# A change to a kernel

A Trainium2 kernel in raw Bass. Each change is traced through the code before it is run; then its result is given, and at the end why.

## The inputs

From the reference program:

~~~python
D_MODEL = 1024
BATCH = 1
SEQ = 256
DEPTH = 1
GRID_W = 64
CTX_LEN = 256
N_MIXERS = 2
A_HEADS = 4
A_DK = 128
A_DV = 256
N_DIR = 2
CHUNK = 64
D_FF = 2816
EPS = 1e-6
A_PROJ = 2 * A_HEADS * A_DK + A_HEADS * A_DV + D_MODEL + 2 * N_DIR * A_HEADS
N_A = sum(1 for i in range(DEPTH) if i % N_MIXERS == 0)
N_B = DEPTH - N_A
DEPTH_2 = 2
N_A_LAYERS = DEPTH_2 // 2
N_B_LAYERS = DEPTH_2 - N_A_LAYERS
N_SUBLAYERS = 3
GLA_HEADS = 4
GLA_DK = D_MODEL // 2 // GLA_HEADS
GLA_DV = D_MODEL // GLA_HEADS
GLA_GATE_RANK = 16
GLA_TAU = 16.0
GLA_CHUNK = 64
MLA_HEADS = 8
QK_NOPE = 128
QK_ROPE = 64
V_HEAD = 128
KV_LORA = 256
Q_LORA = 384
ROPE_THETA = 10000.0
Q_BLOCK = 128
MAX_POS_OFFSET = 1024
_drawn_inputs = setup_inputs
def setup_inputs(seed=0):
    out = dict(first_inputs(seed))
    for name, value in second_inputs(seed + 1).items():
        if name != "x":
            out[name + "_2"] = value
    return out
def setup_inputs(seed=0):
    import zlib
    import numpy as np
    out = dict(_drawn_inputs(seed))
    spreads = {}
    factors = {'g_ffn': 3.145,
     'a_head_gain': 5.197,
     'f_b_conv': 8.0,
     'kv_cond_b_2': 8.0,
     'mla_g_q_2': 3.983}
    for name, (base, spread) in spreads.items():
        noise = np.random.default_rng([zlib.crc32(name.encode()), seed]).standard_normal(out[name].shape)
        drawn = base * np.exp(spread * noise) if base else spread * noise
        out[name] = __import__('jax').numpy.asarray(drawn.astype(out[name].dtype))
    for name, factor in factors.items():
        out[name] = (out[name] * factor).astype(out[name].dtype)
    return out
~~~

## The kernel

This version passes the check below. Parts that the changes do not touch are left out, as marked.

~~~python
import concourse.bass as bass
from concourse import mybir
from contextlib import ExitStack
import numpy as np
D, SEQ, FF = 1024, 256, 2816
P = 128
DT = D // P
FT = FF // P
HEADS, DK, DV, CHUNK = 4, 128, 256, 64
MLA_HEADS, ROPE, Q_LORA = 8, 64, 384
EPS = 1e-6
TILES = 16
# ... lines 13 to 49 left out
_names = [("ident", P), ("ones", P), ("sel", 8 * P), ("madd", 4 * SEQ), ("reset", SEQ),
# ... lines 51 to 56 left out
def build(nc, w_stream, m_stream, w_gup, xT, ctxT, c_cols, c_row, c2_row, cols_d, const_d,
          pos_d, out_d):
# ... lines 59 to 62 left out
    with ctx:
# ... lines 64 to 66 left out
        def sem(name):
            if name not in sems:
                sems[name] = ctx.enter_context(nc.semaphore(name))
            return sems[name]
# ... lines 71 to 75 left out
        X = sb("X", [P, 2, D])
# ... lines 77 to 123 left out
        OUT = at("OUT", 52, [P, DT, SEQ])
# ... lines 125 to 172 left out
        banks = ctx.enter_context(nc.psum_tensor("bank", [P, 8, 512], f32))
        bank = [banks[:, b] for b in range(8)]
# ... lines 175 to 181 left out
        ident, ones = cst("ident"), cst("ones")
# ... lines 183 to 216 left out
        def act_first_half(act, c):
# ... lines 218 to 223 left out
            nc.scalar.activation(w_hi(c, 0, HALF), raw[:, c % RAW_SLOTS, 0:HALF], ACT.Copy).then_inc(s_hih, 1)
        def act_second_half(act, c):
            act.wait_ge(s_raw[c % RAW_SLOTS], 16 * (c // RAW_SLOTS + 1))
            nc.scalar.activation(w_hi(c, HALF, CW), raw[:, c % RAW_SLOTS, HALF:], ACT.Copy).then_inc(s_hi, 1)
# ... lines 228 to 236 left out
        def act_split(act, c):
# ... lines 238 to 242 left out
            nc.scalar.activation(w_hi(c, 0, CW), raw[:, c % RAW_SLOTS], ACT.Copy).then_inc(s_hi, 1)
        def act_half_split(act, c, half):
# ... lines 245 to 249 left out
            ins = nc.scalar.activation(w_hi(c, a, b), raw[:, c % RAW_SLOTS, a:b], ACT.Copy)
# ... lines 251 to 259 left out
        def mm(out, lhsT, rhs, start):
            return nc.tensor.matmul(out, lhsT, rhs, start=start, stop=True, skip_group_check=True)
        def mm3(out, c, s, rhi, rlo, start):
            wh, wl = w_hi(c, s * P, (s + 1) * P), w_lo(c, s * P, (s + 1) * P)
            mm(out, wh, rhi, start)
            mm(out, wh, rlo, False)
            return mm(out, wl, rhi, False)
        def mm3w(out, c, w, hi, lo, start):
            wh, wl = w_hi(c, w, w + 512), w_lo(c, w, w + 512)
            mm(out, hi, wh, start)
            mm(out, hi, wl, False)
            return mm(out, lo, wh, False)
        def mm3p(out, c, k, hi, lo, start):
# ... lines 273 to 275 left out
            mm(out, hi, wh, start)
            mm(out, hi, wl, False)
            return mm(out, lo, wh, False)
        def mm_rounded(out, c, s, both, start):
            return mm(out, w_hi(c, s * P, (s + 1) * P), both.rearrange("p a n -> p (a n)"), start)
        def mm_rest(out, c, s, hi):
            return mm(out[:, 0:SEQ], w_lo(c, s * P, (s + 1) * P), hi, False)
# ... lines 283 to 295 left out
        def pe_first_chunks(pe, u0, c):
            def out(n, m):
                return bank[4 + n][:, m * SEQ:(m + 1) * SEQ]
            def high(k, n, m):
                w = w_hi(c + n, (m * DT + k) * P, (m * DT + k + 1) * P)
                mm(out(n, m), w, hhi[:, k], k == 0 and m == 0)
                mm(out(n, m), w, hlo[:, k], False)
            def low(k, n, m):
                return mm(out(n, m), w_lo(c + n, (m * DT + k) * P, (m * DT + k + 1) * P), hhi[:, k], False)
# ... lines 305 to 392 left out
        def act_squares(act, n, src, wait=None, table=True):
# ... lines 394 to 412 left out
        def pe_first_stat(pe):
            pe.wait_ge(s_pair, 1)
            for j in range(2):
                ins = mm(bank[7][:, 0:SEQ], ones, SQF[:, j], j == 0)
# ... lines 417 to 421 left out
        def pe_ctx_stat(pe):
            pe.wait_ge(s_pair, 2)
            for j in range(2):
                ins = mm(stat_bank(N_CTX), ones, SQF[:, j], j == 0)
# ... lines 426 to 428 left out
        def pe_stat(pe, n):
# ... lines 430 to 432 left out
            for j in range(NORMS[n]):
                pe.wait_ge(s_sq, before + j + 1)
                ins = mm(stat_bank(n), ones, sq(n)[:, j], j == 0)
# ... lines 436 to 461 left out
            MODULATED[_name] = _n
            _n += 8 if _name in ("x1", "ctx") else 4 if _name == "kv" else 11
        def dve_modulate(dve, n, A, sh, stage, src, hi=hhi, lo=hlo):
            u0 = U[stage]
            dve.wait_ge(s_rstd, n + 1)
            for j in range(DT + 1):
                if j < DT:
                    if u0 or j >= 3:
                        dve.wait_ge(s_h, u0 + max(j - 2, 0))
                    nc.vector.scalar_tensor_tensor(out=T[:, j % 3], in0=src[:, j], scalar=A(j), in1=rs(n),
                                                   op0=ALU.mult, op1=ALU.mult).then_inc(s_t, 1)
                if j:
                    k = j - 1
                    dve.wait_ge(s_hhi, u0 + k + 1)
                    nc.vector.scalar_tensor_tensor(out=lo[:, k], in0=T[:, k % 3], scalar=sh(k),
                                                   in1=hi[:, k].bitcast(f32), op0=ALU.add,
                                                   op1=ALU.subtract).then_inc(s_h, 1)
        def act_modulate(act, sh, stage, hi=hhi, between=lambda j: None):
            t0 = MODULATED[stage]
            for j in range(DT):
                act.wait_ge(s_t, t0 + j + 1)
                nc.scalar.activation(hi[:, j], T[:, j % 3], ACT.Identity, bias=sh(j)).then_inc(s_hhi, 1)
                between(j)
        U, _n = {}, 0
        for _name in ("x1", "ctx", "lstm_y", "f0", "f1", "gla", "gla_y", "f2", "f3", "kv", "mla", "mla_y", "f4"):
            U[_name] = _n
            _n += 4 if _name == "kv" else 8 if _name in ("x1", "ctx", "lstm_y", "gla_y", "mla_y") else 12
        PIECES = ((0, 2), (2, 4), (4, 6), (6, 8))
        def first_ready(name, k):
            return U[name] + k // 2 + 1
        def second_ready(name, k):
            return U[name] + len(PIECES) + k + 1
        s_rr, s_tw, s_xu = sem("row_rstd"), sem("row_product"), sem("x_rows_updated")
        s_ysq, s_xsq, s_uu = sem("out_rows_squared"), sem("x_half_squared"), sem("half_mean_square")
        s_xg, s_x2 = sem("x_rows_weighted"), sem("x_second_half_squared")
        s_crow, s_cgo = sem("gate_row_loaded"), sem("gate_coefs_ready")
        s_cgt, s_gfin = sem("gate_coefs_turned"), sem("final_gain_row_loaded")
        s_grc, s_gst = sem("gate_rows_copied"), sem("gate_row_stored")
        s_xn, s_tpn = sem("x_rows_normalised"), sem("normalised_transposed")
        POSTS = [s for s in STAGES if s not in PLAIN]
        PRES = [NEXT[s] for s in STAGES if NEXT[s]]
        PRE = {"f0": (24, 32, 2), "f1": (M_COND[0], M_COND[0] + 8, 3), "gla": (M_COND[0] + 24, M_COND[0] + 32, 4),
               "f2": (M_COND[0] + 48, M_COND[0] + 56, 5), "f3": (M_COND[1], M_COND[1] + 8, 6),
               "mla": (M_COND[1] + 24, M_COND[1] + 32, 7), "f4": (M_COND[1] + 48, M_COND[1] + 56, 8),
               "kv": (M_KV, M_KV + 8, 9)}
        XU, _n = {}, 0
        for _s in STAGES:
            XU[_s] = _n
            _n += 8 if _s == "f0" else 4
        OUT_LAST = {"lstm": C_LSTM + 16, "gla": C_GLA + 16, "mla": C_MLA_OUT + 3}
        for _f in range(5):
            OUT_LAST[f"f{_f}"] = C_FFN[_f] + FFN_CHUNKS - 1
        def rn(kind, stage, t):
            return ROW_NORMS.index((kind, stage, t))
        def xrow(t, h):
            return X[:, t, h * 512:(h + 1) * 512]
        KEPT = ("f3", "mla")
        def turned(pre, t, j):
            b, n = (j // 2, j % 2) if t else (((6, 7, 6, 7) if pre in KEPT else (6, 7, 5, 6))[j // 2],
                                              j // 4 * 2 + j % 2)
            return bank[b][:, n * P:(n + 1) * P]
        def bank_turned(t, j):
            return 8 * t + j // 2 * 2 + 2
        def turned_from(pre):
            return 16 * (PRES.index(pre) if pre else len(PRES))
        def pe_pre(pe, pre, t, halves=(0, 1)):
            for half in halves:
                pe.wait_ge(s_xn, 4 * PRES.index(pre) + 2 * t + half + 1)
                for j in range(4 * half, 4 * half + 4):
                    if t == 0 and j == (4 if pre in KEPT else 6):
                        pe.wait_ge(s_t, MODULATED[pre] + 1)
                    if t == 0 and j == 6 and pre in KEPT:
                        pe.wait_ge(s_vt, PRES.index(pre) + 1)
# ... lines 535 to 556 stand in the diff
            dve.wait_ge(s_xsq, OTHERS.index(n) + 1)
            nc.vector.tensor_scalar(uu[:, n:n + 1], ss[:, n, 0:1], 1.0 / D, EPS, ALU.mult, ALU.add).then_inc(s_uu, 1)
        def act_half(act, n):
            alink(act, nc.scalar.activation(uu[:, n:n + 1], ss[:, n, 0:1], ACT.Identity, bias=eps[:, 0:1],
                                            scale=1.0 / D))
        def act_row_rstd(act, n, src, wait, out=False, between=None):
            for h in range(2):
                act.wait_ge(*wait(h))
                ins = nc.scalar.activation(junk, src(h), ACT.Square, accum_out=ss[:, n, h:h + 1])
                if out:
                    ysq[0] += 1
                    ins.then_inc(s_ysq, 1)
                    act.wait_ge(s_ysq, ysq[0])
                    if h == 0:
                        act_half(act, n)
                elif h:
                    alink(act, ins)
                else:
                    ins.then_inc(s_xsq, 1)
                    act.wait_ge(s_xsq, OTHERS.index(n) + 1)
                if h == 0 and between is not None:
                    between()
            if not out:
                act.wait_ge(s_uu, OTHERS.index(n) + 1)
# ... lines 581 to 588 stand in the diff
            for h in range(2):
                act.wait_ge(s_xu, x0 + h + 1)
                ins = nc.scalar.activation(junk, xrow(t, h), ACT.Square, accum_out=ss[:, nf, h:h + 1])
                if h:
                    ins.then_inc(s_x2, 1)
                    act.wait_ge(s_x2, t + 1)
                else:
                    ins.then_inc(s_xsq, 1)
                    act.wait_ge(s_xsq, xs + 1)
                act.wait_ge(s_xg, 2 * t + h + 1)
                ins = nc.scalar.activation(junk, XN[:, h * 512:(h + 1) * 512], ACT.Square,
                                           accum_out=ss[:, np_, h:h + 1])
                if h:
                    alink(act, ins)
                else:
                    ins.then_inc(s_xsq, 1)
                    act.wait_ge(s_xsq, xs + 2)
            act.wait_ge(s_uu, xs + 2)
            alink(act, nc.scalar.activation(rl[:, np_:np_ + 1], ss[:, np_, 1:2], ACT.Ln, bias=uu[:, np_:np_ + 1],
                                            scale=1.0 / D))
            nc.scalar.activation(rr[:, np_:np_ + 1], rl[:, np_:np_ + 1], ACT.Exp, scale=-0.5).then_inc(s_rr, 1)
            alink(act, nc.scalar.activation(rl[:, nf:nf + 1], uu[:, nf:nf + 1], ACT.Ln))
            nc.scalar.activation(rr[:, nf:nf + 1], rl[:, nf:nf + 1], ACT.Exp, scale=-0.5).then_inc(s_rr, 1)
        def act_boundary(act, stage):
            pre = NEXT[stage]
            for t in range(2):
                if stage not in PLAIN:
                    act_row_rstd(act, rn("post", stage, t), lambda h: out_bank(t, h),
                                 lambda h: (s_tw, 4 * STAGES.index(stage) + 3) if t and h == 0
                                 else out_ready(stage, t, h), True,
                                 (lambda: act_half_split(act, DQ, 0) if pre == "mla" else None) if t == 0
                                 else (lambda: act_scaled(act, pre, 0, (0, 1))) if pre
                                 else lambda: act_turned_out(act, 0))
                    if t and pre == "mla":
                        act_half_split(act, DQ, 1)
                    if t and pre:
                        act_scaled(act, pre, 0, (4, 5))
                        act_scaled(act, pre, 0, (6, 7))
                x0 = XU[stage] + 2 * t
                if stage == "f0":
                    act_two_norms(act, t)
                elif pre:
                    act_row_rstd(act, rn("pre", pre, t), lambda h: xrow(t, h), lambda h: (s_xu, x0 + h + 1))
                if pre:
                    if t == 0 and stage in PLAIN:
                        act_scaled(act, pre, 0, (0, 1))
                        act_scaled(act, pre, 0, (4, 5))
                        act_scaled(act, pre, 0, (6, 7))
                elif t:
                    n = rn("post", "f4", 1)
                    act.wait_ge(s_rr, n + 1)
                    nc.scalar.activation(XN[:, 0:P], ident, ACT.Copy, scale=rr[:, n:n + 1]).then_inc(s_dg, 1)
                    act_turned_out(act, 1)
            if pre == "mla":
                act_squares(act, N_KVL, lambda j: halves(4)[j], lambda j: (s_pe, LATENT + 1), False)
            if pre:
                act_scaled(act, pre, 1, range(DT))
        def four(x):
            return x.rearrange("p (a b) -> p a b", a=4)
        def act_scaled(act, name, t, tiles):
            m0, _, q = PRE[name]
            p0 = turned_from("f3" if name == "kv" else name)
            act.wait_ge(s_h, U[name] + (2 if name == "kv" else len(PIECES)) * t)
            for j in tiles:
                act.wait_ge(s_tpn, p0 + bank_turned(t, j))
                ins = nc.scalar.activation(TX[:, j], turned("f3" if name == "kv" else name, t, j), ACT.Identity, bias=mod[:, m0 + j:m0 + j + 1],
                                           scale=coef[:, q, j:j + 1])
                if len(tiles) == DT or j == tiles[-1]:
                    ins.then_inc(s_t, 1)
        def dve_scaled(dve, name, tiles):
            m0, _, q = PRE[name]
            dve.wait_ge(s_tpn, turned_from(name) + bank_turned(0, tiles[-1]))
            for j in tiles:
# ... lines 662 to 674 left out
        def dve_pre(dve, pre, t):
# ... lines 676 to 678 left out
            if p or t:
                dve.wait_ge(s_tpn, 16 * p + 8 * t)
# ... lines 681 to 701 left out
                    nc.vector.tensor_tensor(tok(hlo, k, 1), TX[:, k], tok(hhi, k, 1).bitcast(f32),
                                            ALU.subtract).then_inc(s_h, 1)
        twc = [0]
        def dve_product(dve, stage, t, h):
            si = STAGES.index(stage)
            if t == 0 and h == 0:
                dve.wait_ge(s_crow, 16 * (si + 1))
            if stage in PLAIN or (t, h) == (1, 0):
                dve.wait_ge(*out_ready(stage, t, h))
            else:
                dve.wait_ge(s_ysq, 4 * POSTS.index(stage) + 2 * t + h + 1)
            if t:
                dve.wait_ge(s_xu, XU[stage] + h + 1)
            twc[0] += 1
            nc.vector.tensor_tensor(TW[:, h], out_bank(t, h), crow[:, h * 512:(h + 1) * 512],
                                    ALU.mult).then_inc(s_tw, 1)
        def dve_update(dve, stage, t, behind=lambda h: None):
            if stage == "f0":
                dve.wait_ge(s_gfin, 16)
                dve.wait_ge(s_tpn, 16 * PRES.index("f1") + 8 * t)
            for h in range(2):
                dve.wait_ge(s_tw, twc[0] - 1 + h)
                if stage in PLAIN:
                    nc.vector.tensor_tensor(xrow(t, h), xrow(t, h), TW[:, h], ALU.add).then_inc(s_xu, 1)
                    if stage == "f0":
                        dve.wait_ge(s_xu, XU[stage] + 2 * t + h + 1)
                        nc.vector.tensor_tensor(XN[:, h * 512:(h + 1) * 512], xrow(t, h),
                                                gfin[:, h * 512:(h + 1) * 512], ALU.mult).then_inc(s_xg, 1)
                else:
                    n = rn("post", stage, t)
                    dve.wait_ge(s_rr, n + 1)
                    nc.vector.scalar_tensor_tensor(out=xrow(t, h), in0=TW[:, h], scalar=rr[:, n:n + 1],
                                                   in1=xrow(t, h), op0=ALU.mult, op1=ALU.add).then_inc(s_xu, 1)
                behind(h)
            if stage == "f0":
                nf, np_ = rn("fin", stage, t), rn("pre", "f1", t)
                dve.wait_ge(s_xsq, OTHERS.index(nf) + 1)
                link(dve, nc.vector.tensor_scalar(uu[:, nf:nf + 1], ss[:, nf, 0:1], 1.0 / D, EPS, ALU.mult, ALU.add))
                dve.wait_ge(s_xsq, OTHERS.index(np_) + 1)
                link(dve, nc.vector.tensor_scalar(uu[:, np_:np_ + 1], ss[:, np_, 0:1], 1.0 / D, None, ALU.mult))
                dve.wait_ge(s_x2, t + 1)
                nc.vector.scalar_tensor_tensor(out=uu[:, nf:nf + 1], in0=ss[:, nf, 1:2], scalar=1.0 / D,
                                               in1=uu[:, nf:nf + 1], op0=ALU.mult, op1=ALU.add).then_inc(s_uu, 1)
                dve.wait_ge(s_uu, OTHERS.index(nf) + 1)
                nc.vector.scalar_tensor_tensor(out=uu[:, np_:np_ + 1], in0=uu[:, nf:nf + 1], scalar=EPS,
                                               in1=uu[:, np_:np_ + 1], op0=ALU.mult, op1=ALU.add).then_inc(s_uu, 1)
        def dve_final_rows(dve, t):
            n = rn("fin", "f0", t)
            dve.wait_ge(s_rr, rn("pre", "f1", t) + 1)
            for h in range(2):
                nc.vector.scalar_tensor_tensor(out=xrow(t, h), in0=xrow(t, h), scalar=rr[:, n:n + 1],
                                               in1=gfin[:, h * 512:(h + 1) * 512], op0=ALU.mult,
                                               op1=ALU.mult).then_inc(s_xu, 1)
        def dve_boundary(dve, stage):
            pre = NEXT[stage]
            for t in range(2):
                if t == 0:
                    dve_product(dve, stage, 0, 0)
                elif pre:
                    dve_scaled(dve, pre, (2, 3))
                if t and pre:
                    dve_first_piece(dve, pre, 0)
                    dve_first_piece(dve, pre, 1)
                dve_product(dve, stage, t, 1)
                if t and pre:
                    dve_update(dve, stage, t, lambda h: dve_first_piece(dve, pre, 2 + h))
                elif t == 0 or stage != "f4":
                    dve_update(dve, stage, t)
                if pre and stage != "f0":
                    dve_half(dve, rn("pre", pre, t))
                if t == 0:
                    dve_product(dve, stage, 1, 0)
                if pre:
                    dve_pre(dve, pre, t)
# ... lines 776 to 781 stand in the diff
                dve_second_tiles(dve, pre)
        def pe_gate_row(pe, stage, out):
            pe.wait_ge(s_cgo, STAGES.index(stage) + 1)
            nc.tensor.transpose(out, gcol[:].rearrange("p a b -> p (a b)"), ident).then_inc(s_cgt, 1)
        def act_gate_row(act, stage, turned_rows):
            si = STAGES.index(stage)
            act.wait_ge(s_cgt, si + 1)
            if si:
                act.wait_ge(s_gst, 16 * (si + (si > 1)))
            nc.scalar.activation(grow[:], turned_rows, ACT.Copy).then_inc(s_grc, 1)
        def pool_gate_store(pool, stage):
            si = STAGES.index(stage)
            pool.wait_ge(s_grc, si + 1)
            pool.dma_start(gate_d[si], grow[DT * si:DT * si + DT]).then_inc(s_gst, 16)
            if stage == "f0":
                pool.dma_start(gate_d[8], grow[DT * 8:DT * 9]).then_inc(s_gst, 16)
        def pool_gate_load(pool, stage):
            si = STAGES.index(stage)
            pool.wait_ge(s_gst, 16 * (si + 1 + (si > 0)))
            if si:
                pool.wait_ge(s_tw, 4 * si)
            else:
                pool.wait_ge(s_arg, 4 * HEADS)
            pool.dma_start(crow, gate_d[si].rearrange("a b -> (a b)").partition_broadcast(P)).then_inc(s_crow, 16)
            if stage == "f0":
                pool.dma_start(gfin[:], gate_d[8].rearrange("a b -> (a b)").partition_broadcast(P)).then_inc(s_gfin, 16)
        def dve_mod_unit(dve, u):
            dve.wait_ge(s_mod[unit_slot(u)], 16 * unit_loads(u))
            if u in (0, COND_UNITS):
                dve.wait_ge(s_cb, 2 if u else 1)
            a = FIRST_MODS + u
            nc.vector.scalar_tensor_tensor(out=unit_row(u), in0=unit_row(u), scalar=1.0,
                                           in1=(cb if u < COND_UNITS else cb2)[:],
                                           op0=ALU.mult, op1=ALU.mult, accum_out=mod[:, a:a + 1]).then_inc(s_mused, 1)
        def mods(dve, n):
            for _ in range(n):
                dve_mod_unit(dve, units[0])
                units[0] += 1
        def dve_mod_bias(dve, a, b):
            dve.wait_ge(s_mused, b - FIRST_MODS)
            link(dve, nc.vector.tensor_tensor(mod[:, a:b], mod[:, a:b], cols[:, a:b], ALU.add))
        def dve_coef_pre(dve, q, scale_at, g, src=None):
            src = mod if src is None else src
            link(dve, nc.vector.scalar_tensor_tensor(out=coef[:, q], in0=src[:, scale_at:scale_at + DT], scalar=1.0,
                                                     in1=g, op0=ALU.add, op1=ALU.mult))
        def dve_gate_coef(dve, stage):
            si = STAGES.index(stage)
            if si:
                dve.wait_ge(s_cgt, si)
            if stage in PLAIN:
                a = 16 if stage == "lstm" else 40
                dve.wait_ge(s_mused, a + 8 - FIRST_MODS)
                if stage == "f0":
                    link(dve, nc.vector.tensor_copy(gcol[:, 8], col("g_final", 0, 8)))
                nc.vector.tensor_tensor(gcol[:, si], mod[:, a:a + 8], cols[:, a:a + 8], ALU.add).then_inc(s_cgo, 1)
                return
            layer, sub, w = {"f1": (0, 0, 0.5), "gla": (0, 1, 1.0), "f2": (0, 2, 0.5),
                             "f3": (1, 0, 0.5), "mla": (1, 1, 1.0), "f4": (1, 2, 0.5)}[stage]
            a = M_COND[layer] + (3 * sub + 2) * DT
            nc.vector.scalar_tensor_tensor(out=gcol[:, si], in0=mod[:, a:a + DT], scalar=w,
                                           in1=ng(layer, sub, 1), op0=ALU.mult, op1=ALU.mult).then_inc(s_cgo, 1)
        def dve_pre_coef(dve, pre):
            _, at_, q = PRE[pre]
            if pre == "f0":
                g = col("g_ffn", 0, 8)
            elif pre == "kv":
                g = col("kv_g", 0, DT)
            else:
                layer, sub = {"f1": (0, 0), "gla": (0, 1), "f2": (0, 2), "f3": (1, 0), "mla": (1, 1), "f4": (1, 2)}[pre]
                g = ng(layer, sub, 0)
            dve_coef_pre(dve, q, at_, g)
        def ng(layer, sub, post):
            return col("norm_g", ((layer * 3 + sub) * 2 + post) * DT, DT)
        def mcol(a):
# ... lines 856 to 880 left out
        def pe_ffn(pe, f):
# ... lines 882 to 893 left out
            def turn():
# ... lines 895 to 897 left out
                for n in range(2):
                    for m in range(2):
                        for t in range(2):
                            ins = nc.tensor.transpose(up_bank(n)[:, m * SEQ + t * P:m * SEQ + (t + 1) * P],
                                                      TW[:, t, n * SEQ + m * P:n * SEQ + (m + 1) * P], ident)
# ... lines 903 to 955 left out
        def act_ffn(act, f, rows=lambda t: None, after=()):
# ... lines 957 to 959 left out
            nc.scalar.activation(TW[:, 0], bank[4][:], ACT.Copy).then_inc(s_ub, 1)
# ... lines 961 to 965 left out
            nc.scalar.activation(TW[:, 1], bank[5][:], ACT.Copy).then_inc(s_ub, 1)
# ... lines 967 to 974 left out
            def part(t):
# ... lines 976 to 979 left out
                nc.scalar.activation(GU[:, t % 2], banks[:, b:b + 2, SEQ:], ACT.Copy).then_inc(s_part, 1)
            for t in range(FT):
# ... lines 982 to 1002 left out
                nc.scalar.activation(hid_hi[:, t], T[:, t % 3], ACT.Copy).then_inc(s_hidhi, 1)
# ... lines 1004 to 1080 left out
        s_out = sem("output_stored")
# ... lines 1082 to 1109 left out
        def pe_fill(pe, b, w, src, times):
            for _ in range(times):
                mm(bank[b][:, 0:src.shape[-1]], w, src, True)
        def pe_lstm(pe):
            c = C_LSTM
            def turn_x(n):
                t, h = GROUPS[n]
                for j in range(4):
                    ins = nc.tensor.transpose(bank[X_BANKS[n]][:, j * P:(j + 1) * P],
                                              XF[:, 4 * h + j, t * P:(t + 1) * P], ident)
# ... lines 1120 to 1123 left out
            for k in range(DT):
# ... lines 1125 to 1130 left out
                for g in range(4):
                    if g % 2 == 0:
                        pe.wait_ge((s_loh, s_lo)[g // 2], k + 1)
                    mm(bank[g][:], c4[:, k], w_hi(k, g * 512, (g + 1) * 512), k == 0)
                    ins = mm(bank[g][:], c4[:, k], w_lo(k, g * 512, (g + 1) * 512), False)
# ... lines 1136 to 1139 left out
            for g in range(4):
                pe.wait_ge((s_mrow, s_mrow2)[g // 2], g % 2 + 1)
                for m in range(4 * g, 4 * g + 4):
                    ins = nc.tensor.transpose(bank[7][:, SEQ + 4 * m:SEQ + 4 * m + 4], mrow[:, m * P:(m + 1) * P],
                                              ident[0:4, 0:4])
# ... lines 1145 to 1147 left out
            pe_fill(pe, 3, ident, XF[:, 0], 4)
# ... lines 1149 to 1180 left out
            def scores(h):
                if h:
                    pe.wait_ge(s_p, 2 * h)
                for st in range(4):
                    ins = mm(bank[st // 2][:, (st % 2) * SEQ:(st % 2 + 1) * SEQ], K[:, h, st * P:(st + 1) * P],
                             Q[:, h], True)
                ins.then_inc(s_s, 1)
            def head_rows(h, t):
                if h:
                    pe.wait_ge(s_y1, 2 * h + t - 1)
                for n, d in enumerate((1, 0)):
                    pe.wait_ge(s_p, 2 * h + n + 1)
                    keys_of = [st for st in range(4) if st < 2 or (st - 2 >= t if d else st - 2 <= t)]
                    for st in keys_of:
                        ins = mm(row_bank(t, d)[:, 0:DV + 1], EF[h % 2][:, d, st, t * P:(t + 1) * P], V[:, st, h],
                                 st == 0)
                ins.then_inc(s_num, 1)
            def turn_head(h):
# ... lines 1199 to 1201 left out
                for v in range(2):
                    for t in range(2):
                        ins = nc.tensor.transpose(turned_bank(h)[:, v * SEQ + t * P:v * SEQ + (t + 1) * P],
                                                  YB[:, h % 2, t, v * P:(v + 1) * P], ident)
# ... lines 1206 to 1220 left out
            for st in range(4):
                ins = nc.tensor.transpose(bank[1][:, st * 36:(st + 1) * 36], ut[:, st * P:(st + 1) * P],
                                          ident[0:36, 0:36])
            for t in range(2):
                ins = nc.tensor.transpose(bank[1][:, (4 + t) * 36:(5 + t) * 36], th[:, t * P:(t + 1) * P],
                                          ident[0:36, 0:36])
# ... lines 1227 to 1256 left out
        def act_lstm(act):
# ... lines 1258 to 1263 left out
            for n in range(2):
                nc.scalar.activation(c4[:, :, 2 * n:2 * n + 1], scol[:, :, n:n + 1], ACT.Copy).then_inc(s_c4h, 1)
# ... lines 1266 to 1268 left out
            def x_tokens(n):
                act.wait_ge(s_xt, n + 1)
                t, h = GROUPS[n]
                nc.scalar.activation(xrow(t, h), bank[X_BANKS[n]][:], ACT.Copy).then_inc(s_xc, 1)
# ... lines 1273 to 1282 left out
            for g in (2, 3):
                act.wait_ge(*((s_mg, 3) if g == 2 else (s_pe, DT)))
                nc.scalar.activation(mrow[:, g * 512:(g + 1) * 512], bank[g][0:4], ACT.Copy).then_inc(s_mrow2, 1)
# ... lines 1286 to 1297 left out
            def values_read(half):
                act.wait_ge(s_pe, c + 7 + 2 * half)
                for b in (1, 3):
                    nc.scalar.activation(V[:, b, 2 * half:2 * half + 2, 0:DV],
                                         bank[b + 4 * half][:].rearrange("p (h v) -> p h v", h=2), ACT.Copy)\
# ... lines 1303 to 1325 left out
            def gate_read(j):
                act.wait_ge(s_pe, c + 9 + j + 1)
                nc.scalar.activation(flat(OS[:, 2 * j:2 * j + 2]), bank[(3, 2)[j % 2]][:], ACT.Copy).then_inc(s_os, 1)
# ... lines 1329 to 1343 left out
            def round_head(h):
                for j in (2 * h, 2 * h + 1):
                    act.wait_ge(s_y, j + 1)
                    nc.scalar.activation(hhi[:, j], T[:, j % 4], ACT.Copy).then_inc(s_hhi, 1)
# ... lines 1348 to 1392 left out
        def dve_lstm(dve):
# ... lines 1394 to 1415 left out
            nc.vector.tensor_reduce(CG[:, 0:2 * FIRST_MODS],
                                    bank[7][:, SEQ:SEQ + 4 * FIRST_MODS].rearrange("p (m t) -> p m t", t=2), AX.X, ALU.add)\
# ... lines 1418 to 1647 left out
        def pe_gla(pe):
# ... lines 1649 to 1668 left out
            for h in range(HEADS):
                ins = mm(bank[4 + h // 2][:, (h % 2) * SEQ:(h % 2 + 1) * SEQ], wgu[:, h * DK:(h + 1) * DK], glow[:],
# ... lines 1671 to 1685 left out
            def scores(h):
# ... lines 1687 to 1691 left out
                for t in range(2):
                    tt = slice(t * P, (t + 1) * P)
                    mm(bank[0][:, tt], GK[:, h, tt], GQ[:, h, tt], t == 0)
                if h == 0:
                    pe_gate_row(pe, "gla", bank[1][:, 256:256 + P])
                for t in range(2):
                    tt = slice(t * P, (t + 1) * P)
                    ins = nc.tensor.transpose(bank[1][:, tt], GKU[:, h, tt], ident)
                ins.then_inc(s_att, 1)
            def updates(h):
# ... lines 1702 to 1704 left out
                for n in range(3):
                    half = slice(64 * (n % 2), 64 * (n % 2) + 64)
                    ins = mm(upd(n), kut[h % 2][half, n // 2], GV[half, n // 2, h * DV:(h + 1) * DV], n < 2)
                ins.then_inc(s_upd, 1)
            def output(h):
# ... lines 1710 to 1718 left out
                for v in range(2):
                    for t in range(2):
                        mm(o[:, v * SEQ + t * P:v * SEQ + (t + 1) * P],
                           GV[:, t, h * DV + v * P:h * DV + (v + 1) * P], att[h % 2][:, t], v == 0 and t == 0)
                    for n in range(1, 4):
                        ins = mm(o[:, v * SEQ + n * CHUNK:v * SEQ + (n + 1) * CHUNK],
# ... lines 1725 to 1757 left out
        def act_gla(act):
# ... lines 1759 to 1763 left out
            nc.scalar.activation(GV[:, 0, 0:512], bank[4][:], ACT.Copy).then_inc(s_gvb, 1)
            act_split(act, c + 3)
            act.wait_ge(s_pe, c + 2)
            nc.scalar.activation(GV[:, 1, 0:512], bank[5][:], ACT.Copy).then_inc(s_gvb, 1)
# ... lines 1768 to 1786 left out
            def keys_read(h):
# ... lines 1788 to 1790 left out
                nc.scalar.activation(flat(kut[h % 2][:]), bank[1][:, 0:SEQ], ACT.Copy).then_inc(s_kut, 1)
# ... lines 1792 to 1797 left out
            def round_head(h):
                for j in (2 * h, 2 * h + 1):
                    act.wait_ge(s_y, 2 * HEADS + j + 1)
                    nc.scalar.activation(hhi[:, j], T[:, j % 2], ACT.Copy).then_inc(s_hhi, 1)
# ... lines 1802 to 1936 left out
        def act_latent(act, l0, n, hi=lhi):
            for j in range(n):
                act.wait_ge(s_lt, l0 + j + 1)
                nc.scalar.activation(hi[:, j], T[:, j], ACT.Copy).then_inc(s_lhi, 1)
# ... lines 1941 to 2031 left out
        def act_kv(act):
# ... lines 2033 to 2038 left out
            for b in (1, 3):
                nc.scalar.activation(flat(KN[:, 2 * b:2 * b + 2]), bank[KEY_BANKS[b]][:], ACT.Copy).then_inc(s_kn, 1)
# ... lines 2041 to 2045 left out
            for t, half, b in VALUE_BANKS[1::2]:
                nc.scalar.activation(VM[:, t, half * 512:(half + 1) * 512], bank[b][:], ACT.Copy).then_inc(s_vm, 1)
# ... lines 2048 to 2072 left out
        def pe_mla(pe):
# ... lines 2074 to 2087 left out
            def scores(h):
# ... lines 2089 to 2092 left out
                for qb in range(2):
# ... lines 2094 to 2096 left out
                    mm(o, QN[:, h, qq], KN[:, h, 0:w], qb == 0)
                    ins = mm(o, QR[:, h % 4 // 2, h // 4, qq], KRM[:, h % 4, 0:w], False)
# ... lines 2099 to 2101 left out
            def transposes(h):
# ... lines 2103 to 2109 left out
                for n in range(3):
                    ins = nc.tensor.transpose(bank[6][:, n * P:(n + 1) * P], SC[:, h % 3, n * P:(n + 1) * P], ident)
                ins.then_inc(s_pt, 1)
            def values(h):
# ... lines 2114 to 2118 left out
                mm(o[:, 0:P], v(0), PT[:, h % 2, 0:P], True)
                mm(o[:, P:], v(0), PT[:, h % 2, P:2 * P], False)
                mm(o[:, P:], v(1), PT[:, h % 2, 2 * P:], False).then_inc(s_pv, 1)
# ... lines 2122 to 2146 left out
        def act_mla(act):
            c = C_MLA_OUT
            act_split(act, UQ2)
            for b in range(4):
# ... lines 2151 to 2153 left out
                nc.scalar.activation(flat(QN[:, 2 * b:2 * b + 2]), bank[QUERY_BANKS[b]][:], ACT.Copy).then_inc(s_qn, 1)
            def round_head(h):
                act.wait_ge(s_pv, h + 1)
                nc.scalar.activation(hhi[:, h], mla_out(h), ACT.Copy).then_inc(s_hhi, 1)
# ... lines 2158 to 2165 left out
            for h in range(MLA_HEADS):
# ... lines 2167 to 2171 left out
                nc.scalar.activation(PT[:, h % 2], bank[6][:, 0:3 * P], ACT.Copy).then_inc(s_ptr, 1)
# ... lines 2173 to 2182 left out
        def dve_mla(dve):
# ... lines 2184 to 2189 left out
            def softmax(h):
# ... lines 2191 to 2197 left out
                for qb in range(2):
                    ins = nc.vector.tensor_reduce(mx[:, h % 2, qb:qb + 1], SC[:, h % 3, qb * P:qb * P + P * (qb + 1)],
                                                  AX.X, ALU.max)
# ... lines 2201 to 2231 left out
        def pe_rest(pe):
            pe_swiglu(pe, 1)
            pe_gla(pe)
            pe_swiglu(pe, 2)
            pe_swiglu(pe, 3)
            pe_kv(pe)
            pe_mla(pe)
            pe_swiglu(pe, 4)
        def act_rest(act):
            act_swiglu(act, 1)
            act_gla(act)
            act_swiglu(act, 2)
            act_swiglu(act, 3)
            act_kv(act)
            act_mla(act)
            act_swiglu(act, 4)
        def dve_rest(dve):
            dve_swiglu(dve, 1)
            dve_gla(dve)
            dve_swiglu(dve, 2)
            dve_swiglu(dve, 3)
            dve_kv(dve)
            dve_mla(dve)
            dve_swiglu(dve, 4)
        @block.tensor
        def _(pe):
            pe_lstm(pe)
            pe_pre(pe, "f0", 0)
            pe_swiglu(pe, 0)
            pe_rest(pe)
        @block.scalar
        def _(act):
            act_lstm(act)
            act_boundary(act, "lstm")
            act_swiglu(act, 0)
            act_rest(act)
        @block.vector
        def _(dve):
            dve_lstm(dve)
            dve_boundary(dve, "lstm")
            dve_swiglu(dve, 0)
            dve_rest(dve)
        @block.sync
        def _(sp):
            sp.dma_start(ccol[:], c_cols).then_inc(s_in[0], 16)
            unit = [0]
            def rows(n):
                for u in range(unit[0], min(n, N_UNITS)):
                    if unit_ahead(u) is not None:
                        sp.wait_ge(s_mused, unit_ahead(u) + 1)
                    sp.dma_start(unit_row(u), m_stream[u]).then_inc(s_mod[unit_slot(u)], 16)
                    unit[0] = u + 1
            def chunks(a, b):
                for c in range(a, b):
                    if c >= RAW_SLOTS:
                        sp.wait_ge(s_pe, c - RAW_SLOTS + 1)
                    a = 0
                    if c in s_rawh:
                        a = HALF
                        sp.dma_start(raw[:, c % RAW_SLOTS, 0:a], w_stream[STREAM[c], :, 0:a]).then_inc(s_rawh[c], 16)
                    sp.dma_start(raw[:, c % RAW_SLOTS, a:], w_stream[STREAM[c], :, a:])\
                        .then_inc(s_raw[c % RAW_SLOTS], 16)
                    if c in EARLY and c not in (C_FFN[2], C_KV + 1):
                        continue
                    ahead = units_ahead[c - 2] if c > DT + 3 else -2
                    rows(ahead + (3 if ahead >= COND_UNITS else 2))
            chunks(0, 4)
            sp.dma_start(XF[:], xT).then_inc(s_in[3], 16)
            sp.dma_start(con[:, 0:2 * P], const_d[:, 0:2 * P]).then_inc(s_in[6], 16)
            chunks(4, 8)
            sp.dma_start(cols[:], cols_d).then_inc(s_in[1], 16)
            chunks(8, 10)
            sp.dma_start(XC[:], ctxT).then_inc(s_in[2], 16)
            chunks(10, 12)
# ... lines 2306 to 2317 stand in the diff
            pool.dma_start(cb[:], c_row.partition_broadcast(P)).then_inc(s_in[4], 16)
            pool.wait_ge(s_mt, 1)
            for d in range(2):
                pool.dma_start(decay_d[:, d], mt[32 * d:32 * d + HEADS]).then_inc(s_dst, 16)
            pool.wait_ge(s_dst, 32)
            pool.wait_ge(s_h, U["ctx"] + DT)
            for n, rows in enumerate((T, SGC)):
                pool.dma_start(rows[:].rearrange("p a b -> p (a b)"),
                               decay_d[2 * n:2 * n + 2].rearrange("h d t -> (h d t)").partition_broadcast(P))\
                    .then_inc(s_bc[n], 16)
            pool_gate_store(pool, "lstm")
            pool.wait_ge(s_in[5], 16)
            pool.dma_start(cb2, c2_row.partition_broadcast(P)).then_inc(s_c2, 16)
            pool_gate_load(pool, "lstm")
            for stage in STAGES[1:]:
                pool_gate_store(pool, stage)
                pool_gate_load(pool, stage)
def _feature_cols(a):
    import numpy as np
    return np.asarray(a).reshape(-1, P).T
def _tiles(w):
    k, m = w.shape
    return w.reshape(k // P, P, m // P, P).transpose(1, 2, 0, 3)
def _by_output(w):
    return _tiles(w).reshape(P, -1, CW).transpose(1, 0, 2)
def _by_input(w):
    return _tiles(w).transpose(0, 2, 1, 3).reshape(P, -1, CW).transpose(1, 0, 2)
def _wide(w):
    k, m = w.shape
    return w.reshape(k // P, P, m // 512, 512).transpose(1, 2, 0, 3).reshape(P, -1, CW).transpose(1, 0, 2)
def _up_pairs(w):
    k = w.shape[0]
    t = _tiles(w).reshape(P, 2, FT, k // P, P)
    return t.transpose(0, 2, 1, 3, 4).reshape(P, FT, CW).transpose(1, 0, 2)
def _padded(a, width):
    import numpy as np
    out = np.zeros(a.shape[:-1] + (width,), a.dtype)
    out[..., :a.shape[-1]] = a
    return out
def _constants():
    import numpy as np
    con = np.zeros((P, N_CONST), np.float32)
    def put(name, a):
        at, w = CON[name]
        con[:a.shape[0], at:at + w] = a.reshape(a.shape[0], -1)
    put("ident", np.eye(P, dtype=np.float32))
    put("ones", np.ones((P, P), np.float32))
    sel = np.zeros((36, 8, P), np.float32)
    for d in range(2):
        for h in range(4):
            sel[32 * d + h, d * 4 + h] = 1
    put("sel", sel)
    s, t = np.arange(P)[:, None], np.arange(SEQ)[None, :]
    no = np.float32(-1e30)
    madd = np.zeros((P, 2, 2, SEQ), np.float32)
    for st in range(2):
        madd[:, 0, st] = np.where(s + P * st <= t, 0, no)
        madd[:, 1, st] = np.where(s + P * st >= t, 0, no)
    put("madd", madd)
    put("reset", np.broadcast_to((np.arange(SEQ) % CHUNK != 0).astype(np.float32), (P, SEQ)))
    i = np.arange(P)[None, :]
    causal = ((s <= i) & (s // CHUNK == i // CHUNK)).astype(np.float32)
    put("causal", np.concatenate([causal, causal], axis=1))
    put("amask", np.concatenate([np.where(i <= s, 0, no), np.zeros((P, P)), np.where(i <= s, 0, no)], axis=1))
    return con
def kernel(**inputs):
    import numpy as np
    import concourse.bacc as bacc
    from concourse.bass_utils import run_bass_kernel_spmd as run
    v = {k: np.asarray(a) for k, a in inputs.items()}
    w_in, w_gla = v["a_w_in"][0], v["gla_w_in_2"][0]
    gates = w_in[:, 3072:]
    wg = np.zeros((D, P), np.float32)
# ... lines 2391 to 2446 left out
    build(nc, **args, out_d=out)
    y = run(nc, [arrays], core_ids=[0]).results[0]["y"]
    return np.ascontiguousarray(np.asarray(y).transpose(2, 1, 0)).reshape(1, SEQ, D)
~~~

## The check

Each version is built for the chip and then run in the instruction-level simulator with its race detector on. The run must end, and the outputs must be finite and agree with the reference within bounds. A version can fail by a data race, a semaphore race, a deadlock, NaN or inf, wrong values, a read of memory that it has not written, or a refusal by the build. The simulator fills memory that was never written with NaN and refuses most reads of bytes that still belong to an earlier tile.

## Change 1, to the kernel above

~~~diff
--- before.py
+++ after.py
@@ -535,22 +535,27 @@
                     nc.tensor.transpose(turned(pre, t, j), XN[:, j * P:(j + 1) * P], ident).then_inc(s_tpn, 1)
         s_dg = sem("last_rstd_diagonal")
         def turned_out(t, j):
+            if t and j >= 6:
+                return bank[0][:, (j - 6) * P:(j - 5) * P]
             return bank[(6, 4)[t] + j // 4][:, (j % 4) * P:(j % 4 + 1) * P]
         def pe_turn_out(pe, t):
-            for j in range(DT):
+            for j in range(6 if t else DT):
                 if t == 0 and j % 4 == 0:
                     pe.wait_ge(s_xu, XU["f4"] + j // 4 + 1)
                 if t == 0:
                     nc.tensor.transpose(turned_out(t, j), X[:, t, j * P:(j + 1) * P], ident).then_inc(s_tpn, 1)
                 else:
                     mm(turned_out(t, j), X[:, t, j * P:(j + 1) * P], ident, j % 4 == 0)
+            if t == 0:
+                for j in (6, 7):
+                    mm(turned_out(1, j), X[:, 1, j * P:(j + 1) * P], ident, j == 6)
         def pe_add_out(pe):
             pe.wait_ge(s_dg, 1)
             for j in range(DT):
                 if j % 4 == 0:
                     pe.wait_ge(s_tw, 4 * STAGES.index("f4") + 3 + j // 4)
                 mm(turned_out(1, j), TW[:, j // 4, (j % 4) * P:(j % 4 + 1) * P], XN[:, 0:P], False).then_inc(s_tpn, 1)
-        s_fo = sem("output_tile_copied")
+        s_fo, s_fb = sem("output_tile_copied"), sem("output_quarter_copied")
         ysq = [0]
         OTHERS = [n for n, (kind, _, _) in enumerate(ROW_NORMS) if kind != "post"]
         def dve_half(dve, n):
@@ -581,8 +586,14 @@
             alink(act, nc.scalar.activation(rl[:, n:n + 1], ss[:, n, 1:2], ACT.Ln, bias=uu[:, n:n + 1], scale=1.0 / D))
             nc.scalar.activation(rr[:, n:n + 1], rl[:, n:n + 1], ACT.Exp, scale=-0.5).then_inc(s_rr, 1)
         def act_turned_out(act, t):
-            act.wait_ge(s_tpn, turned_from(None) + 8 * t + 8)
-            nc.scalar.activation(OUT[:, 4:8, t * P:(t + 1) * P], four(bank[(7, 5)[t]][:]), ACT.Copy).then_inc(s_fo, 1)
+            if t == 0:
+                act.wait_ge(s_tpn, turned_from(None) + 8)
+                nc.scalar.activation(OUT[:, 4:8, 0:P], four(bank[7][:]), ACT.Copy).then_inc(s_fo, 1)
+                return
+            act.wait_ge(s_tpn, turned_from(None) + 14)
+            nc.scalar.activation(OUT[:, 4:6, P:], four(bank[5][:])[:, 0:2], ACT.Copy).then_inc(s_fb, 1)
+            act.wait_ge(s_fb, 1)
+            act.dma_start(out_d[:, 4:6, P:], OUT[:, 4:6, P:]).then_inc(s_out, 16)
         def act_two_norms(act, t):
             nf, np_ = rn("fin", "f0", t), rn("pre", "f1", t)
             x0, xs = XU["f0"] + 2 * t, OTHERS.index(nf)
@@ -776,6 +787,9 @@
                 else:
                     dve.wait_ge(s_tpn, turned_from(None) + 8 * t + 4)
                     nc.vector.tensor_copy(OUT[:, 0:4, t * P:(t + 1) * P], four(bank[(6, 4)[t]][:])).then_inc(s_fo, 1)
+                    if t:
+                        dve.wait_ge(s_tpn, turned_from(None) + 16)
+                        nc.vector.tensor_copy(OUT[:, 6:8, P:], four(bank[0][:])[:, 0:2]).then_inc(s_fo, 1)
             if pre == "mla":
                 dve_split(dve, DQ)
             if pre:
@@ -2306,12 +2320,10 @@
             sp.dma_start(con[:, 2 * P:], const_d[:, 2 * P:]).then_inc(s_in[5], 16)
             chunks(12, N_CHUNKS)
             rows(N_UNITS)
-            for t in range(2):
-                for b in range(2):
-                    sp.wait_ge(s_fo, 2 * t + 2)
-                    sp.dma_start(out_d[:, 4 * b:4 * b + 4, t * P:(t + 1) * P],
-                                 OUT[:, 4 * b:4 * b + 4, t * P:(t + 1) * P]).then_inc(s_out, 16)
-            sp.wait_ge(s_out, 64)
+            for n, t, a, b in ((2, 0, 0, 4), (2, 0, 4, 8), (3, 1, 0, 4), (4, 1, 6, 8)):
+                sp.wait_ge(s_fo, n)
+                sp.dma_start(out_d[:, a:b, t * P:(t + 1) * P], OUT[:, a:b, t * P:(t + 1) * P]).then_inc(s_out, 16)
+            sp.wait_ge(s_out, 80)
         @block.gpsimd
         def _(pool):
             pool.wait_ge(s_lo, C_LSTM + 1)
~~~

### Trace

1. Hunks in order.
 - `turned_out(1, j)` for j = 6, 7 moves from bank 5 columns 256..511 to bank 0 columns 0..255.
 - `pe_turn_out(pe, 1)` runs j = 0..5. `pe_turn_out(pe, 0)` gains two matmuls, reading `X[:, 1]` and writing bank 0.
 - `s_fb` is new.
 - `act_turned_out(1)` copies only bank 5 columns 0..255 to `OUT[:, 4:6, P:]`, increments `s_fb`, waits, and starts a DMA that adds 16 to `s_out`.
 - DVE at t = 1 gains a copy of bank 0 to `OUT[:, 6:8, P:]` with an increment of `s_fo`.
 - SP issues four stores with waits 2, 2, 3, 4 on `s_fo`, then waits for `s_out` 80.

2. Bank 0 before the new write. Could an `f4` output row still be read there? `turned(pre, 1, j)` occupies banks 0..3 and the final turns use 6, 7, 4, 5, so the out banks are plausibly 0..3. The body of `out_bank` is left out. Taking bank 0 as `out_bank(0, 0)`, its readers are the ACT Square (t = 0, h = 0) and `dve_product(dve, "f4", 0, 0)`.
 The new matmuls come after the j = 4 turn, which sits behind `pe.wait_ge(s_xu, XU["f4"] + j // 4 + 1)`, value XU+2. Those two increments are from `dve_update(dve, "f4", 0)`. That update waits for `s_tw` (so the products have read their banks) and for `s_rr >= n + 1`, which ACT raises after both squares and its `s_ysq` waits. Both readers are therefore complete through semaphores. If `out_bank(1, 0)` were bank 0, the later DVE product would collide, but nothing printed says so, and the row-major assignment is the natural one.

3. The operand `X[:, 1]`. Does DVE update it while PE reads it? In `dve_boundary`, the t = 1 pass for `f4` has pre None, and `elif t == 0 or stage != "f4"` is false, so row tile 1 is not updated. Its last writer is the previous stage's update, whose `s_xu` counts lie below XU["f4"]+1. The PE wait covers them.

4. Accumulation bits. In bank 0, j = 6 has start True: it clears the bank's bits and writes columns 0..127. Then j = 7 with start False finds clear bits in columns 128..255 and overwrites. `pe_add_out` later uses start False for j = 6, 7 and adds, since the bits are set, which is how the Trainium skill's PSUM page describes the flags. In bank 5, j = 4 has `j % 4 == 0`, so start True; j = 5 overwrites. Columns 256..511 there are no longer read. Bank 4 is unchanged. t = 0 turns go to banks 6 and 7, whose bits are separate.
 Could something write bank 0 between the turn and the add? The `f4` tail that calls these functions is left out, and so is any `pe_fill` there. If `pe_turn_out(pe, 1)` stands before or after the t = 0 call, neither order touches bank 0.

5. Mathematics of the tile. `mm(out, X[:, 1, block], ident)` gives the block transposed, features by tokens. The add is TW block transposed times the diagonal in `XN[:, 0:P]`. For j = 6, TW index is j // 4 = 1, column block 2, output bank 0 columns 0..127. For j = 7, column block 3, columns 128..255. DVE copies `four(bank[0][:])[:, 0:2]`, shape [128, 2, 128], into `OUT[:, 6:8, P:]`, the same shape, in the right order.

6. Count of `s_tpn` with base B. t = 0 transposes take it to B+8; the two new matmuls add nothing. The adds take it to B+16. DVE's first t = 1 copy waits B+12: j = 0..3 are done and bank 4 is final. ACT waits B+14: j = 4, 5 are done. PE may then be writing bank 0 for j = 6, 7 while ACT reads bank 5: different banks. DVE's last copy waits B+16 and reads bank 0 after the last PE write. ACT's bank 5 and DVE's bank 0 or 4 also differ, and no collision remains here. Matmuls complete in program order, so these counts name particular tiles.

7. Semaphore `s_fo`. Increments: ACT t = 0, DVE t = 0, DVE bank 4, DVE bank 0, total 4. Could wait 2 be met by DVE t = 0 plus DVE bank 4 with ACT's t = 0 copy missing? The bank 4 copy needs an add, the add needs `s_dg`, and ACT issues the diagonal after `act_turned_out(act, 0)`, which is the `between` of the t = 1 norm. Between them ACT also passes waits on later instructions of its own. ACT is a strict FIFO engine and the diagonal's completion follows. The old first wait rested on the same chain, and here it also protects value 3: the set must be ACT t = 0, DVE t = 0, DVE bank 4. Value 4 is all of them. DVE's two t = 1 copies sit on one queue, the second issued later. No other increment can substitute.

8. The ACT store. `act.wait_ge(s_fb, 1)` follows a copy with `.then_inc(s_fb, 1)`, the only increment, so the DMA reads completed bytes. ACT may issue a DMA. `s_out` is assigned in `build` before the engine blocks call this closure, so the name resolves. `OUT[:, 4:6, P:]` and the DRAM slice match in shape [128, 2, 128].

9. Stores and total. Coverage: t = 0 tiles 0:4 and 4:8; t = 1 tiles 0:4, 6:8 from SP and 4:6 from ACT. Eight tiles for each token half, no overlap. Five DMAs give 80, and only the full total is waited for, so mixing the queues on one semaphore is harmless. No smaller wait on `s_out` is printed.

10. `OUT[:, 6:8, P:]` changes writer from ACT to DVE. Are earlier users of that overlaid SBUF ordered? DVE has seen B+16, which follows `s_dg` from ACT and all earlier PE work. ACT's previous accesses precede `s_dg`, so the new writer is at least as well ordered.

11. Deadlock. The PE adds wait for `s_dg` and for `s_tw` up to 4·si+4, raised by `dve_product(dve, "f4", 1, 1)`, which DVE issues before its copies. ACT needs `s_rr`, its own. SP waits last. No cycle forms. The new operands are fp32 PSUM reads by DVE and ACT, which are legal.

12. Weighing. The riskiest access is the early PE write to bank 0 after `pe_turn_out(pe, 0)`; the `s_xu` wait at XU["f4"]+2 closes it against the printed readers. The residual risk is the hidden `out_bank` map and any hidden filler matmul into bank 0. A pass is the forecast.

Verdict before the run: it passes the check (chance of passing: 86 in 100).

### Result

The version passed the check. It also gave the right result on a Trainium2 chip.

## Why change 1 passed

A near version failed with a data race:

~~~text
PsumBankConflict: PSUM bank conflict (core 0): Activation READ(bank) and the earlier PE WRITE(bank) both use PSUM bank 5, partitions 0-31, and nothing orders them: the earlier instruction is PE instruction #7172 and engine Activation is only synchronized with PE instructions through #7170.
Prior Instruction I-8124 :  PE Matmult out=[dt.float32@bank_set+2944:[[4096, 128], [1, 128]]] in=[dt.float32@XN_59_set:[[1024, 128], [1, 128]], dt.float32@SGC_set+896:[[1024, 128], [1, 128]]] start_tensor_calc=False stop_tensor_calc=True tile_size=(128, 128) tile_position=(0, 0)  update:S[normalised_transposed]++1
[cut]
~~~

From that version to this one:

~~~diff
--- before.py
+++ after.py
@@ -536,7 +536,9 @@
         s_dg = sem("last_rstd_diagonal")
         def turned_out(t, j):
+            if t and j >= 6:
+                return bank[0][:, (j - 6) * P:(j - 5) * P]
             return bank[(6, 4)[t] + j // 4][:, (j % 4) * P:(j % 4 + 1) * P]
         def pe_turn_out(pe, t):
-            for j in range(DT):
+            for j in range(6 if t else DT):
                 if t == 0 and j % 4 == 0:
                     pe.wait_ge(s_xu, XU["f4"] + j // 4 + 1)
@@ -545,4 +547,7 @@
                 else:
                     mm(turned_out(t, j), X[:, t, j * P:(j + 1) * P], ident, j % 4 == 0)
+            if t == 0:
+                for j in (6, 7):
+                    mm(turned_out(1, j), X[:, 1, j * P:(j + 1) * P], ident, j == 6)
         def pe_add_out(pe):
             pe.wait_ge(s_dg, 1)
@@ -785,5 +790,5 @@
                     if t:
                         dve.wait_ge(s_tpn, turned_from(None) + 16)
-                        nc.vector.tensor_copy(OUT[:, 6:8, P:], four(bank[5][:])[:, 2:4]).then_inc(s_fo, 1)
+                        nc.vector.tensor_copy(OUT[:, 6:8, P:], four(bank[0][:])[:, 0:2]).then_inc(s_fo, 1)
             if pre == "mla":
                 dve_split(dve, DQ)
~~~

The weak place is the early release of ACT. `act_turned_out` waits only for `turned_from(None) + 14`, so the adds for j = 0..5 are done while those for j = 6 and 7 may still run, and ACT then reads bank 5.

The line that keeps this right is `return bank[0][:, (j - 6) * P:(j - 5) * P]`. It moves j = 6 and 7 out of bank 5.

In the near version both tiles stayed there. The message names a PE matmul into bank 5 at `bank_set+2944`. That is 5·512 + 384, the columns of j = 7, and its operand `SGC_set+896` is 512 + 384. ACT is synchronized only through #7170, which fits j = 5, and #7172 fits j = 7.

The rule is in the message and on the Trainium skill's PSUM page: two engines may not touch one bank in the same partitions at once, disjoint columns included.

The move needs its own start. The j = 6 matmul after the t = 0 turns clears bank 0's bits, j = 7 overwrites, and the later adds accumulate. Those matmuls follow `pe.wait_ge(s_xu, XU["f4"] + j // 4 + 1)` at XU["f4"] + 2, behind the row tile 0 products and squares. The copy of bank 0 waits for `turned_from(None) + 16`.

The trace in hindsight. The forecast was right. Step 6 decided it: at B+14 PE can write only bank 0 while ACT reads bank 5. The final weighing named the bank 0 write as riskiest; the near failure lay in bank 5.

Step 11 is false in "which DVE issues before its copies". The t = 0 copy stands in the loop's t = 0 pass, before `dve_product(dve, "f4", 1, 1)` at t = 1. It waits only for B+4, raised by the t = 0 turns, so no cycle forms.

Step 2 guessed the left-out `out_bank`, and step 4 left the `f4` tail and fillers open. The pass found no conflict from them in the simulator, and the chip run gave the right result.

To carry over. When a wait on a PE count is lowered so that a PSUM reader starts before the last matmuls, check that every matmul still outstanding writes another bank (or at least another quadrant), not merely other columns. If tiles move to a new bank, check who read it last and which matmul there carries the start flag.
